# First attention phase: PE warm-up, input loads split by token group, projection banks, and memory preparation overlapped with the preceding value projections

A Trainium2 kernel in Tile, reviewed for correctness before it was run.

## The reference

~~~python
import math
import jax, jax.numpy as jnp
from jax import lax
import numpy as np
D_MODEL = 1024
BATCH = 1
SEQ = 512
DEPTH = 2
DEC_BATCH = 1
DEC_SEQ = 256
PAST_LEN = 128
N_MIXERS = 2
N_ATTN_LAYERS = (DEPTH + 1) // 2
N_FNET_LAYERS = DEPTH // 2
DA_HEADS = 8
DA_HEAD_DIM = D_MODEL // DA_HEADS // 2
ROPE_THETA = 10000.0
Q_BLOCK = 128
FNET_GROUPS = 4
FNET_GROUP_DIM = D_MODEL // FNET_GROUPS
MEM_TOKENS = 256
XA_HEADS = 4
XA_HEAD_DIM = D_MODEL // XA_HEADS
D_FF = 2816
CONV_WIDTH = 3
NORM_EPS = 1e-6
SUBLN_EPS = 1e-5
kernel_name = "hybrid_diffattn_fnet_encoder"
def rmsnorm(x, g, eps=NORM_EPS):
    xf = x.astype(jnp.float32)
    y = xf * lax.rsqrt(jnp.mean(xf * xf, axis=-1, keepdims=True) + eps)
    return (y * g.astype(jnp.float32)).astype(x.dtype)
def rope_tables(S):
    half = DA_HEAD_DIM // 2
    inv_freq = ROPE_THETA ** (-jnp.arange(0, half, dtype=jnp.float32) * 2.0 / DA_HEAD_DIM)
    ang = jnp.arange(S, dtype=jnp.float32)[:, None] * inv_freq[None, :]
    return jnp.cos(ang), jnp.sin(ang)
def apply_rope(x, cos, sin):
    half = DA_HEAD_DIM // 2
    xf = x.astype(jnp.float32)
    x1, x2 = xf[..., :half], xf[..., half:]
    c = cos[:, None, None, :]
    s = sin[:, None, None, :]
    out = jnp.concatenate([x1 * c - x2 * s, x2 * c + x1 * s], axis=-1)
    return out.astype(x.dtype)
def diff_attention(xn, w_qkv, lam_q1, lam_k1, lam_q2, lam_k2, subln_g, w_o, lambda_init, cos, sin):
    B, S, _ = xn.shape
    qkv = xn @ w_qkv
    q, k, v = jnp.split(qkv, 3, axis=-1)
    q = apply_rope(q.reshape(B, S, DA_HEADS, 2, DA_HEAD_DIM), cos, sin) * (DA_HEAD_DIM ** -0.5)
    k = apply_rope(k.reshape(B, S, DA_HEADS, 2, DA_HEAD_DIM), cos, sin)
    v = v.reshape(B, S, DA_HEADS, 2 * DA_HEAD_DIM)
    f32 = jnp.float32
    lam = (jnp.exp(jnp.sum(lam_q1.astype(f32) * lam_k1.astype(f32)))
           - jnp.exp(jnp.sum(lam_q2.astype(f32) * lam_k2.astype(f32)))
           + lambda_init)
    nb = S // Q_BLOCK
    qb = q.reshape(B, nb, Q_BLOCK, DA_HEADS, 2, DA_HEAD_DIM).transpose(1, 0, 2, 3, 4, 5)
    def block(qblk):
        s = jnp.einsum("bqhcd,bkhcd->bchqk", qblk, k).astype(f32)
        p = jax.nn.softmax(s, axis=-1)
        a = p[:, 0] - lam * p[:, 1]
        return jnp.einsum("bhqk,bkhe->bqhe", a.astype(v.dtype), v)
    o = lax.map(block, qb)
    o = o.transpose(1, 0, 2, 3, 4).reshape(B, S, DA_HEADS, 2 * DA_HEAD_DIM)
    o = rmsnorm(o, subln_g, SUBLN_EPS) * (1.0 - lambda_init)
    return o.reshape(B, S, D_MODEL) @ w_o
def fourier_mix(xn, w_in, w_out):
    B, S, _ = xn.shape
    u = (xn @ w_in).reshape(B, S, FNET_GROUPS, FNET_GROUP_DIM)
    f = jnp.fft.fft2(u.astype(jnp.float32), axes=(1, 3), norm="ortho").real
    return f.astype(xn.dtype).reshape(B, S, D_MODEL) @ w_out
def cross_attention(xn, memn, w_q, w_kv, w_o):
    B, S, _ = xn.shape
    M = memn.shape[1]
    q = (xn @ w_q).reshape(B, S, XA_HEADS, XA_HEAD_DIM) * (XA_HEAD_DIM ** -0.5)
    kv = (memn @ w_kv).reshape(B, M, 2, XA_HEADS, XA_HEAD_DIM)
    k, v = kv[:, :, 0], kv[:, :, 1]
    s = jnp.einsum("bqhd,bmhd->bhqm", q, k).astype(jnp.float32)
    p = jax.nn.softmax(s, axis=-1).astype(v.dtype)
    o = jnp.einsum("bhqm,bmhd->bqhd", p, v).reshape(B, S, D_MODEL)
    return o @ w_o
def dwconv3(h, w, b):
    hp = jnp.pad(h, ((0, 0), (1, 1), (0, 0)))
    return hp[:, :-2] * w[0] + hp[:, 1:-1] * w[1] + hp[:, 2:] * w[2] + b
def conv_glu(xn, w_up, conv_w, conv_b, w_down):
    gate, val = jnp.split(xn @ w_up, 2, axis=-1)
    gate = dwconv3(gate, conv_w, conv_b)
    return (jax.nn.gelu(gate) * val) @ w_down
def trunk(x, mem, norm_mix_g, norm_xattn_g, norm_mem_g, norm_ffn_g, final_norm_g,
          attn_w_qkv, attn_lambda_q1, attn_lambda_k1, attn_lambda_q2, attn_lambda_k2,
          attn_subln_g, attn_w_o, fnet_w_in, fnet_w_out,
          xattn_w_q, xattn_w_kv, xattn_w_o,
          ffn_w_up, ffn_conv_w, ffn_conv_b, ffn_w_down):
    S = x.shape[1]
    cos, sin = rope_tables(S)
    for i in range(DEPTH):
        h = rmsnorm(x, norm_mix_g[i])
        j = i // N_MIXERS
        if i % N_MIXERS == 0:
            lambda_init = 0.8 - 0.6 * math.exp(-0.3 * i)
            x = x + diff_attention(h, attn_w_qkv[j], attn_lambda_q1[j], attn_lambda_k1[j],
                                   attn_lambda_q2[j], attn_lambda_k2[j], attn_subln_g[j],
                                   attn_w_o[j], lambda_init, cos, sin)
        else:
            x = x + fourier_mix(h, fnet_w_in[j], fnet_w_out[j])
        x = x + cross_attention(rmsnorm(x, norm_xattn_g[i]), rmsnorm(mem, norm_mem_g[i]),
                                xattn_w_q[i], xattn_w_kv[i], xattn_w_o[i])
        x = x + conv_glu(rmsnorm(x, norm_ffn_g[i]), ffn_w_up[i], ffn_conv_w[i],
                         ffn_conv_b[i], ffn_w_down[i])
    return rmsnorm(x, final_norm_g)
def setup_inputs(seed: int = 0) -> dict:
    key = jax.random.key(seed)
    ks = jax.random.split(key, 28)
    D, F = D_MODEL, D_FF
    def w(k, shape, fan_in):
        return jax.random.normal(k, shape, jnp.float32) * (fan_in ** -0.5)
    def gain(k, shape):
        return 1.0 + 0.05 * jax.random.normal(k, shape, jnp.float32)
    return {
        "x_prompt": jax.random.normal(ks[0], (BATCH, SEQ, D), jnp.float32),
        "x_sample": jax.random.normal(ks[1], (DEC_BATCH, DEC_SEQ, D), jnp.float32),
        "mem_prompt": jax.random.normal(ks[2], (BATCH, MEM_TOKENS, D), jnp.float32),
        "mem_sample": jax.random.normal(ks[3], (DEC_BATCH, MEM_TOKENS, D), jnp.float32),
        "norm_mix_g": gain(ks[4], (DEPTH, D)),
        "norm_xattn_g": gain(ks[5], (DEPTH, D)),
        "norm_mem_g": gain(ks[6], (DEPTH, D)),
        "norm_ffn_g": gain(ks[7], (DEPTH, D)),
        "final_norm_g": gain(ks[8], (D,)),
        "attn_w_qkv": w(ks[9], (N_ATTN_LAYERS, D, 3 * D), D),
        "attn_lambda_q1": 0.1 * jax.random.normal(ks[10], (N_ATTN_LAYERS, DA_HEAD_DIM), jnp.float32),
        "attn_lambda_k1": 0.1 * jax.random.normal(ks[11], (N_ATTN_LAYERS, DA_HEAD_DIM), jnp.float32),
        "attn_lambda_q2": 0.1 * jax.random.normal(ks[12], (N_ATTN_LAYERS, DA_HEAD_DIM), jnp.float32),
        "attn_lambda_k2": 0.1 * jax.random.normal(ks[13], (N_ATTN_LAYERS, DA_HEAD_DIM), jnp.float32),
        "attn_subln_g": gain(ks[14], (N_ATTN_LAYERS, 2 * DA_HEAD_DIM)),
        "attn_w_o": w(ks[15], (N_ATTN_LAYERS, D, D), D),
        "fnet_w_in": w(ks[16], (N_FNET_LAYERS, D, D), D),
        "fnet_w_out": w(ks[17], (N_FNET_LAYERS, D, D), D),
        "xattn_w_q": w(ks[18], (DEPTH, D, D), D),
        "xattn_w_kv": w(ks[19], (DEPTH, D, 2 * D), D),
        "xattn_w_o": w(ks[20], (DEPTH, D, D), D),
        "ffn_w_up": w(ks[21], (DEPTH, D, 2 * F), D),
        "ffn_conv_w": w(ks[22], (DEPTH, CONV_WIDTH, F), CONV_WIDTH),
        "ffn_conv_b": 0.02 * jax.random.normal(ks[23], (DEPTH, F), jnp.float32),
        "ffn_w_down": w(ks[24], (DEPTH, F, D), F),
    }
def reference(x_prompt, x_sample, mem_prompt, mem_sample,
              norm_mix_g, norm_xattn_g, norm_mem_g, norm_ffn_g, final_norm_g,
              attn_w_qkv, attn_lambda_q1, attn_lambda_k1, attn_lambda_q2, attn_lambda_k2,
              attn_subln_g, attn_w_o, fnet_w_in, fnet_w_out,
              xattn_w_q, xattn_w_kv, xattn_w_o,
              ffn_w_up, ffn_conv_w, ffn_conv_b, ffn_w_down):
    weights = (norm_mix_g, norm_xattn_g, norm_mem_g, norm_ffn_g, final_norm_g,
               attn_w_qkv, attn_lambda_q1, attn_lambda_k1, attn_lambda_q2, attn_lambda_k2,
               attn_subln_g, attn_w_o, fnet_w_in, fnet_w_out,
               xattn_w_q, xattn_w_kv, xattn_w_o,
               ffn_w_up, ffn_conv_w, ffn_conv_b, ffn_w_down)
    y_prompt = trunk(x_prompt, mem_prompt, *weights)
    y_sample = trunk(x_sample, mem_sample, *weights)
    return (y_prompt, y_sample)
_drawn_inputs = setup_inputs
def setup_inputs(seed=0):
    import zlib
    import numpy as np
    out = dict(_drawn_inputs(seed))
    spreads = {}
    factors = {'norm_xattn_g': 8.0, 'norm_mem_g': 6.307, 'attn_lambda_q1': 8.0, 'ffn_conv_b': 4.632}
    for name, (base, spread) in spreads.items():
        noise = np.random.default_rng([zlib.crc32(name.encode()), seed]).standard_normal(out[name].shape)
        drawn = base * np.exp(spread * noise) if base else spread * noise
        out[name] = __import__('jax').numpy.asarray(drawn.astype(out[name].dtype))
    for name, factor in factors.items():
        out[name] = (out[name] * factor).astype(out[name].dtype)
    return out
~~~

## The kernel before

This version passed the check below.

Parts that the change does not touch are left out, as marked.

~~~python
import math
from contextlib import ExitStack, contextmanager
from itertools import chain
import concourse.bass as bass
import concourse.tile as tile
from concourse import mybir
from concourse.masks import make_identity
from concourse._compat import with_exitstack
F32 = mybir.dt.float32
F32R = mybir.dt.float32r
AF = mybir.ActivationFunctionType
ALU = mybir.AluOpType
AX = mybir.AxisListType
PSUM = bass.MemoryType.PSUM
P = 128
D = 1024
KC = D // P
SP_, SS_ = 512, 256
T = SP_ + SS_
M = 512
GROUPS = ((0, SP_), (SP_, SS_))
NTC = T // P
DFF = 2816
NFF = DFF // P
DA_HEADS = 8
XA_HEADS = 4
FG = 4
EPS = 1e-6
SUB_EPS = 1e-5
LAMBDA_INIT = 0.8 - 0.6 * math.exp(-0.3 * 0)
SPB = 5
SLICES = (1.2, 2.5, 0)
XSLICES = (1.0, 2.9, 0.6)
FF_BLOCKS = ((0, 6), (6, 12), (12, 18), (18, 22))
NB = T // 2
WRAW, WHL = 3, 4
V_MIX, V_XAT, V_MEM, V_FFN = 0, 16, 32, 48
V_FIN = 64
V_SUB = 72
V_CW = 73
V_CB = V_CW + 2 * 3 * NFF
NVEC = V_CB + 2 * NFF
FP_ = SP_ // 2 + 2
NF = FP_ + SS_ // 2 + 2
NS = 392
HALF = ((0, FP_), (FP_, NF - FP_))
MH = P + 2
NHID = MH + P
@with_exitstack
def trunk_kernel(ctx: ExitStack, tc: tile.TileContext, a: dict):
    nc = tc.nc
    f32 = lambda ap: ap.bitcast(F32)
    def move(out, in_):
        nc.sync.dma_start(out=f32(out), in_=f32(in_))
    cpool = ctx.enter_context(tc.tile_pool(name="cpool", bufs=1))
    wpool = ctx.enter_context(tc.tile_pool(name="wpool", bufs=1))
    pages = ctx.enter_context(tc.tile_pool(name="pages", bufs=1))
    small = ctx.enter_context(tc.tile_pool(name="small", bufs=1))
    ident = cpool.tile([P, P], F32, name="ident")
    make_identity(nc, ident)
    ones = cpool.tile([P, 1], F32, name="ones")
    nc.vector.memset(ones, 1.0)
    mhalf = cpool.tile([P, 4], F32, name="mhalf")
    nc.vector.memset(mhalf, -0.5)
    nc.scalar.activation(cpool.tile([P, 1], F32, name="warm"), ones, AF.Exp)
    vec = cpool.tile([P, NVEC], F32, name="vec")
    nc.sync.dma_start(out=vec, in_=a["vec"])
    def col(c, n=1):
        return vec[:, c:c + n]
    def dram(name, shape):
# ... lines 71 to 73 left out
    o_scr = dram("o_scr", [DA_HEADS, 2, P, T])
    v_scr = dram("v_scr", [2, NTC, P, D])
    xk_scr = [dram(f"xk_scr{i}", [2, KC, P, M]) for i in range(2)]
    xv_scr = [dram(f"xv_scr{i}", [2, 4, P, D]) for i in range(2)]
# ... lines 78 to 83 left out
    def banks(name, **counts):
        with tc.tile_pool(name=f"ps_{name}", bufs=1, space=PSUM, reuse_waits="tile") as pool:
            phase.append((pool, counts))
            yield
            phase.pop()
    phase = []
    def bank(tag, name):
        pool, counts = phase[-1]
        return pool.tile([P, 512], F32, tag=tag, name=name, bufs=counts[tag])
    def psg(name):
        return bank("g", name)
    def pss(name):
        return bank("s", name)
    def page(which, name, width=T):
        return pages.tile([P, 2 * NS], F32R, tag=which, name=name, bufs=16)[:, :width]
    def halves(which, name):
        return page(which, name, 2 * NS).rearrange("p (e s) -> p e s", e=2)[:, :, :NF]
    def load_w(src, k, n, name, pool_l=False, into=None, pieces=1):
        raw = wpool.tile([P, k, n], F32, tag="raw", name=f"r_{name}", bufs=WRAW)
        if into is None:
            hi = wpool.tile([P, k, n], F32R, tag="whi", name=f"h_{name}", bufs=WHL)
            lo = wpool.tile([P, k, n], F32R, tag="wlo", name=f"l_{name}", bufs=WHL)
# ... lines 106 to 114 left out
    def mm3(ps, w, x, first, last):
# ... lines 116 to 118 left out
        nc.tensor.matmul(out=ps, lhsT=wl, rhs=xh, start=False, stop=last)
    def seventh(ps, w, form, first=True):
        for p in range(4):
            wh, wl = w[0][:, p, :], w[1][:, p, :]
# ... lines 123 to 125 left out
            nc.tensor.matmul(out=ps, lhsT=wl, rhs=xh, start=False, stop=p == 3, skip_group_check=True)
    def gemm_steps(ps, w, acts, sl):
        n = len(acts)
        for kc in range(n):
            mm3(ps, (w[0][:, kc, :], w[1][:, kc, :]),
                (acts[kc][0][:, sl], acts[kc][1][:, sl]), kc == 0, kc == n - 1)
            yield 3 * (sl.stop - sl.start) / 2400
    def gemm(ps, w, acts, sl):
        for _ in gemm_steps(ps, w, acts, sl):
            pass
    def run(steps, time=1e9):
        for t in steps:
            time -= t
            if time <= 0:
                return
    def split(hi, lo, src):
        nc.scalar.copy(out=hi, in_=src)
        nc.vector.tensor_tensor(out=lo, in0=src, in1=f32(hi), op=ALU.subtract)
    def scaled_split(hi, lo, src, g):
        nc.scalar.activation(hi, src, AF.Copy, scale=g)
        nc.vector.scalar_tensor_tensor(out=lo, in0=src, scalar=g, in1=f32(hi),
                                       op0=ALU.mult, op1=ALU.subtract)
    class Stats:
        def __init__(self, name, width=T):
            self.name = name
            self.acc = small.tile([P, T], F32, tag="acc", name=f"acc_{name}", bufs=1)
            self.seen = set()
            self.rs = small.tile([P, NTC], F32, tag="rs", name=f"rs_{name}", bufs=3)
            self.n = 0
        def add(self, src, off, n, pool=None):
            self.n += 1
            sl = slice(off, off + n)
            if off not in self.seen:
                self.seen.add(off)
                nc.scalar.activation(self.acc[:, sl], src, AF.Square)
                return
            sq = (pool or small).tile([P, n if pool else 512], F32, tag="sq", name=f"sq_{self.name}{self.n}", bufs=1 if pool else 2)
            nc.scalar.activation(sq[:, :n], src, AF.Square)
            nc.gpsimd.tensor_tensor(out=self.acc[:, sl], in0=self.acc[:, sl], in1=sq[:, :n],
                                    op=ALU.add)
        def finish(self, groups=GROUPS):
            for off, n in groups:
                j0, nj = off // P, n // P
                rstd(self.rs[:, j0:j0 + nj], self.acc, off, nj, D, EPS, f"{self.name}{off}")
            return self.rs
    def rstd(out, sq, off, nj, dim, eps, name):
        pt = pss(f"pt_{name}")
        for j in range(nj):
            nc.tensor.matmul(out=pt[:, j:j + 1], lhsT=sq[:, off + j * P:off + (j + 1) * P],
                             rhs=ones, start=True, stop=True)
        ms = small.tile([P, 4], F32, tag="ms", name=f"ms_{name}", bufs=4)
        if isinstance(eps, float):
            nc.vector.tensor_scalar(out=ms[:, :nj], in0=pt[:, :nj], scalar1=1.0 / dim, scalar2=eps,
                                    op0=ALU.mult, op1=ALU.add)
        else:
            nc.vector.scalar_tensor_tensor(out=ms[:, :nj], in0=pt[:, :nj], scalar=1.0 / dim, in1=eps,
                                           op0=ALU.mult, op1=ALU.add)
        nc.gpsimd.tensor_tensor(out=out, in0=ms[:, :nj], in1=mhalf[:, :nj], op=ALU.pow)
    def bcast_rows(ps, rs, nj):
        for j in range(nj):
            nc.tensor.transpose(out=ps[:, j * P:(j + 1) * P],
                                in_=rs[:, j:j + 1].broadcast_to([P, P]), identity=ident)
    def bcast_all(rs, pool, name, groups=GROUPS, tag="rbc", bufs=1, width=T):
        rb = pool.tile([P, width], F32, tag=tag, name=name, bufs=bufs)
        for off, n in groups:
            pb = pss(f"pb_{name}{off}")
            bcast_rows(pb, rs[:, off // P:(off + n) // P], n // P)
            nc.scalar.copy(out=rb[:, off:off + n], in_=pb[:, :n])
        return rb
    def new_acts(which, name):
        return [(page(which, f"{name}h{c}"), page(which, f"{name}l{c}")) for c in range(KC)]
    def mem_prepare(pool, layer, which, rbc_m):
        acts = []
        for c in range(KC):
            t = pool.tile([P, M], F32, tag="sp", name=f"mt{layer}_{c}", bufs=SPB)
            nc.sync.dma_start(out=t, in_=a["memT"][:, c, :])
            nc.vector.scalar_tensor_tensor(out=t, in0=t, scalar=col(V_MEM + 8 * layer + c),
                                           in1=rbc_m, op0=ALU.mult, op1=ALU.mult)
            hi, lo = page(which, f"mnh{layer}_{c}")[:, :M], page(which, f"mnl{layer}_{c}")[:, :M]
            nc.scalar.copy(out=hi, in_=t)
            nc.vector.tensor_tensor(out=lo, in0=t, in1=f32(hi), op=ALU.subtract)
            acts.append((hi, lo))
        return acts
    def spill(pool, tag, bufs, ps, dst_hi, dst_lo, name, scale=None):
        n = ps.shape[-1]
        hi = pool.tile([P, 512], F32, tag=tag, name=f"sph_{name}", bufs=bufs)[:, :n].bitcast(F32R)
        lo = pool.tile([P, 512], F32, tag=tag, name=f"spl_{name}", bufs=bufs)[:, :n].bitcast(F32R)
        if scale is None:
            split(hi, lo, ps)
        else:
            scaled_split(hi, lo, ps, scale)
        move(dst_hi, hi)
        move(dst_lo, lo)
    def mem_kv(pool, layer, acts):
        blocks = ([(f"xk{layer}_{n}", [(a["xk"][layer, n], P)]) for n in range(KC)]
                  + [(f"xv{layer}_{cb}", [(a["xv"][layer, cb, h], 256) for h in range(2)]) for cb in range(4)])
        def load(b):
            name, parts = blocks[b]
            return [load_w(src, KC * P // n, n, f"{name}{i}", False) for i, (src, n) in enumerate(parts)]
        w = load(0)
        for b in range(len(blocks)):
            now, w = w, None
            if b < KC:
                w = load(b + 1) if b + 1 < KC else None
                ps = psg(f"xk{layer}_{b}")
                yield from gemm_steps(ps, now[0], acts, slice(0, M))
                spill(pool, "sp", SPB, ps, xk_scr[layer][0, b], xk_scr[layer][1, b], f"k{layer}_{b}")
                w = w or load(b + 1)
                continue
            cb = b - KC
            cs = slice(cb * 256, (cb + 1) * 256)
            for mc in range(4):
                ps = psg(f"xv{layer}_{cb}{mc}")
                yield from token_major(ps[:, :256], acts, mc, now)
                spill(pool, "sp", SPB, ps[:, :256], xv_scr[layer][0, mc, :, cs], xv_scr[layer][1, mc, :, cs],
                      f"v{layer}_{cb}{mc}")
            if b + 1 < len(blocks):
                w = load(b + 1)
    def token_major(ps, acts, tcn, w2):
        ts = slice(tcn * P, (tcn + 1) * P)
        for kc in range(KC):
            wh, wl = w2[kc // 4]
            xh, xl = acts[kc]
            nc.tensor.matmul(out=ps, lhsT=xh[:, ts], rhs=wh[:, kc % 4, :], start=kc == 0, stop=False)
            nc.tensor.matmul(out=ps, lhsT=xh[:, ts], rhs=wl[:, kc % 4, :], start=False, stop=False)
            nc.tensor.matmul(out=ps, lhsT=xl[:, ts], rhs=wh[:, kc % 4, :], start=False,
                             stop=kc == KC - 1)
            yield 3 * 256 / 2400
    def residual(new, name, weights, acts, x_src, x_dst, each):
        tiles = []
        for n in range(KC):
            w = load_w(weights(n), KC, P, f"{name}w{n}")
            x = new(f"{name}x{n}")
            nc.sync.dma_start(out=x, in_=x_src(n))
            for off, ln in GROUPS:
                sl = slice(off, off + ln)
                ps = psg(f"{name}{n}_{off}")
                gemm(ps[:, :ln], w, acts, sl)
                nc.vector.tensor_tensor(out=x[:, sl], in0=ps[:, :ln], in1=x[:, sl], op=ALU.add)
                each(n, x, off, ln)
            if x_dst is not None:
                nc.sync.dma_start(out=x_dst[n], in_=x)
            tiles.append(x)
        return tiles
    def feed(stats, acts, gcol):
        def each(n, xn, off, ln):
            sl = slice(off, off + ln)
            scaled_split(acts[n][0][:, sl], acts[n][1][:, sl], xn[:, sl], col(gcol + n))
            stats.add(xn[:, sl], off, ln)
        return each
    def cross_attention(layer, acts, finish, pq, po, units=()):
        with tc.tile_pool(name=f"xa{layer}", bufs=1, reuse_waits="tile") as pool:
            q = new_acts(pq, f"xq{layer}")
            o = new_acts(po, f"xo{layer}")
            def query(n):
                w = load_w(a["xq"][layer, n], KC, P, f"xq{layer}_{n}")
                for off, ln in GROUPS:
                    sl = slice(off, off + ln)
                    ps = psg(f"xq{layer}_{n}_{off}")
                    yield from gemm_steps(ps[:, :ln], w, acts, sl)
                    split(q[n][0][:, sl], q[n][1][:, sl], ps[:, :ln])
            run(query(0))
            rs16 = pool.tile([P, NTC], F32, name=f"rs16_{layer}")
            nc.vector.tensor_scalar(out=rs16, in0=finish(), scalar1=1.0 / 16.0, scalar2=None, op0=ALU.mult)
            run(query(1))
            def load_head(h):
                kt, vt = [], []
                for i in range(2):
                    t = pool.tile([P, 2, M], F32R, tag=f"kt{i}", name=f"kt{layer}_{h}{i}", bufs=2)
                    move(t, xk_scr[layer][i, 2 * h:2 * h + 2].rearrange("c p m -> p c m"))
                    kt.append(t)
                    t = pool.tile([P, 4, 256], F32R, tag=f"vt{i}", name=f"vt{layer}_{h}{i}", bufs=2)
                    move(t, xv_scr[layer][i, :, :, h * 256:(h + 1) * 256].rearrange("c p e -> p c e"))
                    vt.append(t)
                return kt, vt
            def softmax(h, u, kt):
                nm = f"{layer}_{h}{u}"
                m0 = 0 if u < 2 else 256
                sc = bank("c", f"xs{nm}").rearrange("p (c m) -> p c m", c=2)
# ... lines 305 to 312 left out
                mx = pool.tile([P, 2], F32, tag="mx", name=f"mx{nm}", bufs=3)
# ... lines 314 to 316 left out
                p = pool.tile([P, 2, 256], F32, tag="p", name=f"p{nm}", bufs=3)
                sm = pool.tile([P, 2], F32, tag="sm", name=f"sm{nm}", bufs=3)
# ... lines 319 to 327 left out
            def transposed(h, u, p):
# ... lines 329 to 334 left out
                ph = pool.tile([P, 2, 256], F32R, tag="ph", name=f"ph{nm}", bufs=2)
                pl = pool.tile([P, 2, 256], F32R, tag="pl", name=f"pl{nm}", bufs=2)
# ... lines 337 to 374 left out
    class Forms:
        def __init__(self, layer, p_alt, p_in, xe):
            src = ([page(p_alt, f"bf{layer}_{i}") for i in range(16)] + xe
                   + [page(p_in, f"bf{layer}_{i}") for i in range(26, 28)])
            self.hi, self.lo, self.late = src[0::2], src[1::2], src[26:]
        def slot(self, pair, i):
            return (pair * 3 + i // 2, i % 2) if i < 6 else (12 + pair // 2, pair % 2)
        def form(self, i):
# ... lines 383 to 387 left out
        def feed(self, pool, stats, gcol, side):
            f, last = {}, {}
            def each(n, xn, off, ln):
# ... lines 391 to 395 left out
                if n % 2 == 0:
                    f[pair] = pool.tile([P, 8, NB], F32, tag="F", name=f"F{gcol}_{pair}", bufs=2)
# ... lines 398 to 415 left out
    def ffn(layer, pool, forms, extra, hidp, finish, x_keep, make_last):
        hs_buf = []
        for i in range(2):
            hb = pool.tile([P, T + 3], F32, name=f"hs{layer}{i}")
# ... lines 420 to 422 left out
        B = [forms.form(i) for i in range(7)]
# ... lines 424 to 427 left out
        def halves_of(tag, name, src):
            n = src.shape[1]
            hi = wpool.tile([P, n, P], F32R, tag="whi", name=f"h_{name}", bufs=WHL)
            lo = wpool.tile([P, n, P], F32R, tag="wlo", name=f"l_{name}", bufs=WHL)
            split(hi, lo, src)
            return hi, lo
        def prepare(j):
            nm = f"{layer}_{j}"
            rg = wpool.tile([P, KC, P], F32, tag="raw", name=f"r_g{nm}", bufs=WRAW)
            rv = wpool.tile([P, KC, P], F32, tag="raw", name=f"r_v{nm}", bufs=WRAW)
# ... lines 438 to 441 left out
            w = {}
            def put(names, pair):
                for i, k in enumerate(names):
                    w[k] = [t[:, i * h:(i + 1) * h, :] for t in pair]
            put(("A11", "A12"), halves_of("g", f"A{nm}", rg))
            s23 = pool.tile([P, KC, P], F32, tag="S", name=f"s23{nm}", bufs=2)
            s14 = pool.tile([P, KC, P], F32, tag="S", name=f"s14{nm}", bufs=2)
# ... lines 449 to 456 left out
        def small_tile(tag, name, width, bufs):
            return pool.tile([P, width], F32, tag=tag, name=f"{name}{layer}", bufs=bufs)
# ... lines 459 to 515 left out
        def down(n, w, j0, j1, x, off, ln, last, each, ps=None):
# ... lines 517 to 526 left out
            nc.gpsimd.tensor_tensor(out=x[:, sl], in0=x[:, sl], in1=t[:, :ln], op=ALU.add)
        def load(n, j0, j1, into=None):
            return load_w(a["down"][layer, n][:, j0:j1, :], j1 - j0, P, f"d{layer}_{j0}{n}", into=into)
        units[0] = prepare(0)
        first_half(0)
        for b, (j0, j1) in enumerate(FF_BLOCKS):
            last = b == len(FF_BLOCKS) - 1
            for j in range(j0 + (b > 0), j1 + (not last)):
# ... lines 535 to 538 left out
                close(j)
            if not last:
                for n in range(KC):
                    w = load(n, j0, j1)
                    x = small_tile("xs", f"xs{b}{n}", T, 2)
                    nc.sync.dma_start(out=x, in_=x_keep[n])
                    for off, ln in GROUPS:
                        down(n, w, j0, j1, x, off, ln, False, None)
                    nc.sync.dma_start(out=x_keep[n], in_=x)
                continue
            xr = [extra(f"xr{n}_", F32) for n in range(KC)]
# ... lines 550 to 552 left out
            for n in range(KC):
                nc.sync.dma_start(out=xr[n], in_=x_keep[n])
                ws.append(load(n, j0, j1, None if n < 4 else spare[n - 4]))
            order = ("s", "s", "b1", "b1", "b2", "b3", "b2", "b3")
            hids = [hid(j) for j in range(j0, j1)]
            for off, ln in GROUPS:
                sl = slice(off, off + ln)
                ps = [None] * KC
                early = 6 if off == 0 else 0
                for part in (0, 1):
                    for n in range(KC):
                        k0, k1 = (0, j1 - j0 - 1) if part == 0 else (j1 - j0 - 1, j1 - j0)
                        if n >= early:
                            if part == 0:
                                continue
                            k0 = 0
                        if ps[n] is None:
                            ps[n] = bank(order[n], f"fd{layer}_{j0}{n}_{off}")
                        for k in range(k0, k1):
                            mm3(ps[n][:, :ln], (ws[n][0][:, k, :], ws[n][1][:, k, :]),
                                [t[:, sl] for t in hids[k]], k == 0, k == j1 - j0 - 1)
                        if part:
                            down(n, ws[n], j0, j1, xr[n], off, ln, True, each, ps[n])
            return done()
    nlam = cpool.tile([P, 1], F32, name="nlam")
    gsub = cpool.tile([P, 1], F32, name="gsub")
    nc.vector.tensor_scalar(out=gsub, in0=col(V_SUB), scalar1=1.0 - LAMBDA_INIT, scalar2=None, op0=ALU.mult)
    acts_a = new_acts("pa", "xa")
    a_banks = ExitStack()
    a_banks.enter_context(banks("a", g=3, c=3, s=2))
    with tc.tile_pool(name="a", bufs=1, reuse_waits="tile") as pool:
        def load_x(c):
            t = f32(page("pb", f"xc{c}"))
            nc.sync.dma_start(out=t, in_=a["xT"][:, c, :])
            return t
        xs = [load_x(0)]
        w_first = [load_w(a["qk"][0, 0, 0], KC, P, "q0a", pieces=2)]
        xs += [load_x(c) for c in (1, 2)]
        w_first.append(load_w(a["qk"][0, 0, 1], KC, P, "q0b"))
        xs += [load_x(c) for c in range(3, KC)]
        for c in range(KC):
            for off, ln in GROUPS:
                sl = slice(off, off + ln)
                scaled_split(acts_a[c][0][:, sl], acts_a[c][1][:, sl], xs[c][:, sl], col(V_MIX + c))
        st = Stats("x0")
        for c in range(KC):
            for off, ln in GROUPS:
                st.add(xs[c][:, off:off + ln], off, ln)
        lamv = pool.tile([P, 512], F32, tag="t1", name="lamv", bufs=2)[:, :256].rearrange("p (k d) -> p k d", k=4)
        nc.sync.dma_start(out=lamv, in_=a["lam"].broadcast_to([P, 4, 64]))
        lprod = pool.tile([P, 512], F32, tag="t2", name="lprod", bufs=2)[:, :128].rearrange("p (k d) -> p k d", k=2)
        lsum = pool.tile([P, 2], F32, name="lsum")
        nc.vector.tensor_tensor(out=lprod, in0=lamv[:, 0:2], in1=lamv[:, 2:4], op=ALU.mult)
        nc.vector.reduce_sum(out=lsum, in_=lprod, axis=AX.X)
        nc.scalar.activation(lsum, lsum, AF.Exp)
        nc.vector.tensor_tensor(out=nlam, in0=lsum[:, 1:2], in1=lsum[:, 0:1], op=ALU.subtract)
        nc.vector.tensor_scalar(out=nlam, in0=nlam, scalar1=LAMBDA_INIT, scalar2=None, op0=ALU.subtract)
        cs = pool.tile([P, 2, SP_], F32, name="cs")
        nc.sync.dma_start(out=cs, in_=a["rope"])
        csk = pool.tile([P, 2, T], F32, name="csk")
        rs0 = st.rs
        rs8 = cpool.tile([P, NTC], F32, name="rs8")
        def key_tables():
            st.finish()
            nc.vector.tensor_scalar(out=rs8, in0=rs0, scalar1=1.0 / 8.0, scalar2=None, op0=ALU.mult)
            rbc0 = bcast_all(rs0, pool, "rbc0", tag="rot", bufs=4)
            for i in range(2):
                for off, ln in GROUPS:
                    nc.vector.tensor_tensor(out=csk[:, i, off:off + ln], in0=cs[:, i, :ln],
                                            in1=rbc0[:, off:off + ln], op=ALU.mult)
        def project(hp, isk, w=None):
            nm = f"{'k' if isk else 'q'}{hp}"
            wa, wb = w or [load_w(a["qk"][hp, isk, i], KC, P, f"{nm}{i}", hp > 0) for i in range(2)]
            outs = [[pool.tile([P, T], F32R, tag="rot", name=f"rot{nm}{i}{j}", bufs=4) for j in range(2)]
                    for i in range(2)]
            for off, ln in GROUPS:
                sl = slice(off, off + ln)
                pa, pb = psg(f"pa{nm}{off}"), psg(f"pb{nm}{off}")
                yield from gemm_steps(pa[:, :ln], wa, acts_a, sl)
                yield from gemm_steps(pb[:, :ln], wb, acts_a, sl)
                if isk and hp == 0 and off == 0:
                    key_tables()
                cc, ss = (csk[:, 0, sl], csk[:, 1, sl]) if isk else (cs[:, 0, :ln], cs[:, 1, :ln])
                for i, (u, v, op) in enumerate(((pa, pb, ALU.subtract), (pb, pa, ALU.add))):
                    t1 = pool.tile([P, 512], F32, tag="t1", name=f"t1{nm}{off}{i}", bufs=2)
                    t2 = pool.tile([P, 512], F32, tag="t2", name=f"t2{nm}{off}{i}", bufs=2)
                    nc.vector.tensor_tensor(out=t1[:, :ln], in0=u[:, :ln], in1=cc, op=ALU.mult)
                    nc.vector.tensor_tensor(out=t2[:, :ln], in0=v[:, :ln], in1=ss, op=ALU.mult)
                    nc.gpsimd.tensor_tensor(out=t1[:, :ln], in0=t1[:, :ln], in1=t2[:, :ln], op=op)
                    split(outs[i][0][:, sl], outs[i][1][:, sl], t1[:, :ln])
            scr = k_scr if isk else q_scr
            for i in range(2):
                for j in range(2):
                    for hh in range(2):
                        move(scr[2 * hp + hh, j, i], outs[i][j][64 * hh:64 * hh + 64, :])
        def project_v(cb):
            w2 = [load_w(a["v"][cb, h], 4, 256, f"v{cb}{h}") for h in range(2)]
            for tcn in range(NTC):
                ps = psg(f"v{cb}{tcn}")
                yield from token_major(ps[:, :256], acts_a, tcn, w2)
                sl = slice(cb * 256, (cb + 1) * 256)
                spill(pool, "sp", SPB, ps[:, :256], v_scr[0, tcn, :, sl], v_scr[1, tcn, :, sl], f"v{cb}{tcn}",
                      scale=rs0[:, tcn:tcn + 1])
        def memory(layer, which):
            rbm = psg(f"rbm{layer}")
            bcast_rows(rbm, rsm, M // P)
            yield from mem_kv(pool, layer, mem_prepare(pool, layer, which, rbm))
        run(project(0, 0, w_first))
        run(project(0, 1))
        run(project_v(0))
        stm = Stats("mem")
        for c in range(KC):
            raw = pool.tile([P, M], F32, tag="sp", name=f"mst{c}", bufs=SPB)
            nc.sync.dma_start(out=raw, in_=a["memT"][:, c, :])
            stm.add(raw, 0, M)
        for hp in (1, 2):
            run(project(hp, 0))
            run(project(hp, 1))
            run(project_v(hp))
        rsm = stm.finish(((0, M),))
        fill = chain(project(3, 0), project(3, 1), project_v(3), memory(0, "pa"), memory(1, "pa"))
        def load_head(h):
            kst, qh_, ql_, vh = [], [], [], []
            for c in range(2):
                t = page("pb", f"kst{h}{c}")
                move(t, k_scr[h].rearrange("j i (r c) t -> c (j i r) t", c=2)[c])
                kst.append(t)
                for j, lst in ((0, qh_), (1, ql_)):
                    t = page("pb", f"qst{h}{c}{j}")
                    for r in range(2):
                        move(t[64 * r:64 * r + 64, :],
                             q_scr[h, j].rearrange("i (r c) t -> c (i r) t", c=2)[c])
                    lst.append(t)
            for j in range(2):
                t = page("pb", f"vh{h}{j}").rearrange("p (c e) -> p c e", c=NTC)
                move(t, v_scr[j, :, :, h * P:(h + 1) * P].rearrange("c p e -> p c e"))
                vh.append(t)
            return kst, qh_, ql_, vh
        def softmax(h, u, qc, sm, kst, qh_, ql_):
            k0, nk = (0, SP_) if u < 2 else (SP_, SS_)
            tq = 2 * u + qc
            nm = f"{h}_{tq}"
            ts = slice(tq * P, (tq + 1) * P)
            p = pool.tile([P, 2, 512], F32, tag="p", name=f"p{nm}", bufs=2)
            mx = pool.tile([P, 2], F32, tag="mx", name=f"mx{nm}", bufs=3)
            rt = pool.tile([P, 1], F32, tag="rt", name=f"rt{nm}", bufs=3)
            scs = []
            for c in range(2):
                sc = bank("c", f"sc{nm}{c}")
                ks = kst[c][:, k0:k0 + nk]
                nc.tensor.matmul(out=sc[:, :nk], lhsT=qh_[c][:, ts], rhs=ks, start=True, stop=False)
                nc.tensor.matmul(out=sc[:, :nk], lhsT=ql_[c][:, ts], rhs=ks, start=False, stop=True)
                nc.vector.reduce_max(out=mx[:, c:c + 1], in_=sc[:, :nk], axis=AX.X)
                scs.append(sc)
            nc.vector.tensor_scalar(out=mx, in0=mx, scalar1=rs8[:, tq:tq + 1], scalar2=-1.0,
                                    op0=ALU.mult, op1=ALU.mult)
            for c in range(2):
                nc.scalar.activation(p[:, c, :nk], scs[c][:, :nk], AF.Exp, bias=mx[:, c:c + 1],
                                     scale=rs8[:, tq:tq + 1], accum_out=sm[:, c, qc:qc + 1])
            nc.vector.reciprocal(out=rt, in_=sm[:, 1, qc:qc + 1])
            nc.vector.tensor_scalar(out=rt, in0=rt, scalar1=sm[:, 0, qc:qc + 1], scalar2=nlam[:, 0:1],
                                    op0=ALU.mult, op1=ALU.mult)
            nc.vector.tensor_scalar(out=p[:, 1, :nk], in0=p[:, 1, :nk], scalar1=rt[:, 0:1], scalar2=None,
                                    op0=ALU.mult)
            nc.gpsimd.tensor_tensor(out=p[:, 0, :nk], in0=p[:, 0, :nk], in1=p[:, 1, :nk], op=ALU.add)
            return p
        def transposed(h, u, qc, p, aT):
            nkc = (SP_ if u < 2 else SS_) // P
            tp = pss(f"tp{h}{u}{qc}")
            for kc in range(nkc):
                nc.tensor.transpose(out=tp[:, kc * P:(kc + 1) * P], in_=p[:, 0, kc * P:(kc + 1) * P],
                                    identity=ident)
# ... lines 725 to 727 left out
        def values(h, u, aT, vh):
# ... lines 729 to 733 left out
            osb = pool.tile([P, 256], F32, tag="osb", name=f"osb{h}{u}", bufs=2)
            nc.scalar.copy(out=osb, in_=av)
            osq = small.tile([P, 512], F32, tag="sq", name=f"osq{h}{u}", bufs=2)[:, :256]
            nc.scalar.activation(osq, osb, AF.Square)
            return osb, osq
        def sub_norm(h, u, sm, osq):
            ro = pool.tile([P, 2], F32, tag="ro", name=f"ro{h}{u}", bufs=2)
            e = pool.tile([P, 2], F32, tag="e", name=f"e{h}{u}", bufs=2)
# ... lines 742 to 745 left out
        def normed(h, u, ro, osb):
# ... lines 747 to 754 left out
            parts = [pool.tile([P, 256], F32R, tag="ot", name=f"ot{h}{u}{j}", bufs=4) for j in range(2)]
# ... lines 756 to 761 left out
        for i in range(len(tiles) + 2):
            if i < len(tiles):
                h, u, qc = tiles[i]
                if h not in heads:
                    heads[h] = load_head(h)
                    if h == DA_HEADS - 1:
                        late[h] = [pool.tile([P, T], F32R, tag="rot", name=f"oa{h}{j}", bufs=4) for j in range(2)]
                if not qc:
                    sums[h, u] = pool.tile([P, 2, 2], F32, tag="sm", name=f"sm{h}{u}", bufs=4)
# ... lines 771 to 775 left out
            if 1 <= i <= len(tiles):
                h, u, qc = tiles[i - 1]
                if not qc:
                    aTs[h, u] = [pool.tile([P, 4, 256], F32R, tag=f"aT{j}", name=f"aT{h}{u}{j}", bufs=2)
# ... lines 780 to 797 left out
        residual(lambda name: f32(pool.tile([P, T], F32R, tag="rot", name=name, bufs=4)), "oa_", lambda n: a["o"][n],
                 o_a, lambda n: a["xT"][:, n, :], x_scr[1], feed(st, acts, V_XAT))
    a_banks.close()
    FIRST = ((0, 0), (0, 1), (1, 0), (1, 1), (2, 0))
# ... lines 802 to 814 left out
    def fold_weights(pool, units):
# ... lines 816 to 820 left out
        def tile_(tag, name, dtype=F32):
            return pool.tile([P, KC // 2, P], dtype, tag=tag, name=f"{tag}{name}", bufs=1)
# ... lines 823 to 845 left out
    def attend_and_feed(layer, acts, finish, x_in, p_in, p_alt, make_last):
        with banks(f"xa{layer}", g=4, c=2, s=2):
            units = [] if layer else fold_units()
            o = cross_attention(layer, acts, finish, p_alt, p_in, units[:12])
            outer = ffn_pools[layer].enter_context(tc.tile_pool(name=f"ffo{layer}", bufs=1, reuse_waits="tile"))
            extra = lambda name, dtype=F32R: outer.tile([P, T], dtype, tag="xe", name=f"{name}{layer}", bufs=10)
# ... lines 852 to 854 left out
            with tc.tile_pool(name=f"xo{layer}", bufs=1, reuse_waits="tile") as pool:
                side = fold_weights(pool, units[12:])
                residual(lambda name: pool.tile([P, T], F32, tag="xr", name=name, bufs=3), f"ob{layer}_",
# ... lines 858 to 860 left out
        with ffn_pools[layer], banks(f"ffn{layer}", b1=2, b2=2, b3=2, s=2):
            pool = ffn_pools[layer].enter_context(tc.tile_pool(name=f"ffn{layer}", bufs=1, reuse_waits="tile"))
# ... lines 863 to 865 left out
    def load_first(b):
        w = [wpool.tile([P, KC, P], F32R, tag=t, name=f"fi{b}{t}", bufs=WHL) for t in ("whi", "wlo")]
# ... lines 868 to 870 left out
    def into_mixer(pool, xr):
        st = Stats("x3")
        acts = [[halves("pb", f"x3{p}{c}") for p in "hl"] for c in range(KC)]
        gs = [cpool.tile([P, KC], F32, name=f"gs{off}") for off, _ in GROUPS]
# ... lines 875 to 898 left out
        def fold(i, c):
            off, ln = GROUPS[i]
            h0, hn = HALF[i]
            t = pool.tile([P, T + 1], F32, tag="c", name=f"xm{i}{c}", bufs=2)[:, :SP_ + 1]
# ... lines 903 to 905 left out
            eo = pool.tile([P, T], F32, tag="v", name=f"eo{i}{c}", bufs=2)
# ... lines 907 to 915 left out
    with banks("fnet", g=4, s=4):
        with tc.tile_pool(name="fnet", bufs=1, reuse_waits="tile") as pool:
            def load_out(n):
                hi, lo = [wpool.tile([P, 2, FG, P], F32R, tag=t, name=f"fo_{t}{n}", bufs=WHL) for t in ("whi", "wlo")]
                raw = wpool.tile([P, 2, FG, P], F32, tag="raw", name=f"fo_r{n}", bufs=WRAW)
# ... lines 921 to 923 left out
            def parts(shape, name):
                return [pool.tile(shape, F32R, name=f"{name}{i}") for i in "hl"]
            ab = parts([P, NTC // 2, FG, NHID], "ab")
            fny = pool.tile([P, NF], F32R, name="fny")
            nc.gpsimd.memset(f32(fny), 0.0)
            wny = pool.tile([P, D], F32R, name="wny")
            def table(name, shape):
                raw = pool.tile([P] + shape, F32, tag="tr", name=f"{name}r", bufs=2)
# ... lines 932 to 935 left out
            def exact(name, shape):
                raw = pool.tile(shape, F32, tag="tr", name=f"{name}r", bufs=2)
                nc.sync.dma_start(out=raw, in_=a[name])
                t = pool.tile(shape, F32R, name=name)
# ... lines 940 to 956 left out
            ready[FIRST[4]] = load_first(4)
            def step(h0, hn, kc, g, i, w, ps):
                mm3(ps[:, h0:h0 + hn], (w[0][:, kc, :], w[1][:, kc, :]),
                    [t[:, i, h0:h0 + hn] for t in acts3[kc]], kc == 0, kc == KC - 1)
# ... lines 961 to 972 left out
            raw = pool.tile([P, KC, 36], F32, tag="tr", name="nywr", bufs=2)
# ... lines 974 to 976 left out
            uny = pool.tile([P, NF], F32R, name="uny")
# ... lines 978 to 985 left out
            raw = wpool.tile([P, D], F32, tag="raw", name="wnyr", bufs=WRAW)
# ... lines 987 to 1051 left out
            for n in range(KC):
# ... lines 1053 to 1064 left out
                ev = pool.tile([P, NF], F32, tag="ev", name=f"ev{n}", bufs=2)
# ... lines 1066 to 1106 left out
def _constants(np):
# ... lines 1108 to 1111 left out
    rope = np.stack([np.tile(np.repeat(t.T, 2, 0), (2, 1)) for t in (np.cos(ang), np.sin(ang))], axis=1)
# ... lines 1113 to 1172 left out
def kernel(**inputs):
# ... lines 1174 to 1178 left out
    for name, v in _layout(np, inputs).items():
        arrays[f"in_{name}"] = v
        args[name] = nc.dram_tensor(f"in_{name}", v.shape, mybir.dt.from_np(v.dtype), kind="ExternalInput").ap()
    args["yT"] = nc.dram_tensor("out_yT", (P, KC, T), F32, kind="ExternalOutput").ap()
# ... lines 1183 to 1188 left out
~~~

## The change

The change aims to keep TensorE busy at the start of the kernel and at two seams in the fill work behind attention. Dummy identity matmuls warm the array, `x` arrives one token group at a time, and the early rotary projections use an idle score bank for their second product. Memory preparation becomes a `Memory` object whose loads and scaling run during the last value projection. Its high and low pages are laid out chunk by chunk as the previous activations are read for the last time, and the next weights are requested early through `next(then)`.

~~~diff
--- before.py
+++ after.py
@@ -33,8 +33,9 @@
 XSLICES = (1.0, 2.9, 0.6)
 FF_BLOCKS = ((0, 6), (6, 12), (12, 18), (18, 22))
 NB = T // 2
 WRAW, WHL = 3, 4
+WARM = 16
 V_MIX, V_XAT, V_MEM, V_FFN = 0, 16, 32, 48
 V_FIN = 64
 V_SUB = 72
 V_CW = 73
@@ -193,20 +194,29 @@
             nc.scalar.copy(out=rb[:, off:off + n], in_=pb[:, :n])
         return rb
     def new_acts(which, name):
         return [(page(which, f"{name}h{c}"), page(which, f"{name}l{c}")) for c in range(KC)]
-    def mem_prepare(pool, layer, which, rbc_m):
-        acts = []
-        for c in range(KC):
-            t = pool.tile([P, M], F32, tag="sp", name=f"mt{layer}_{c}", bufs=SPB)
-            nc.sync.dma_start(out=t, in_=a["memT"][:, c, :])
-            nc.vector.scalar_tensor_tensor(out=t, in0=t, scalar=col(V_MEM + 8 * layer + c),
-                                           in1=rbc_m, op0=ALU.mult, op1=ALU.mult)
-            hi, lo = page(which, f"mnh{layer}_{c}")[:, :M], page(which, f"mnl{layer}_{c}")[:, :M]
-            nc.scalar.copy(out=hi, in_=t)
-            nc.vector.tensor_tensor(out=lo, in0=t, in1=f32(hi), op=ALU.subtract)
-            acts.append((hi, lo))
-        return acts
+    class Memory:
+        def __init__(self, pool, layer, which):
+            self.pool, self.layer, self.which = pool, layer, which
+            self.acts = []
+        def load(self, rs):
+            self.rbc = psg(f"rbm{self.layer}")
+            bcast_rows(self.rbc, rs, M // P)
+            self.ts = []
+            for c in range(KC):
+                tag, bufs = ("rot", 4) if c < 4 else (f"t{1 + c % 2}", 2)
+                t = self.pool.tile([P, T if c < 4 else M], F32, tag=tag, name=f"mt{self.layer}_{c}", bufs=bufs)[:, :M]
+                nc.sync.dma_start(out=t, in_=a["memT"][:, c, :])
+                self.ts.append(t)
+        def scale(self, cs):
+            for c in cs:
+                nc.vector.scalar_tensor_tensor(out=self.ts[c], in0=self.ts[c], scalar=col(V_MEM + 8 * self.layer + c),
+                                               in1=self.rbc, op0=ALU.mult, op1=ALU.mult)
+        def lay_out(self, c):
+            pair = [page(self.which, f"mn{p}{self.layer}_{c}")[:, :M] for p in "hl"]
+            split(*pair, self.ts[c])
+            self.acts.append(pair)
     def spill(pool, tag, bufs, ps, dst_hi, dst_lo, name, scale=None):
         n = ps.shape[-1]
         hi = pool.tile([P, 512], F32, tag=tag, name=f"sph_{name}", bufs=bufs)[:, :n].bitcast(F32R)
         lo = pool.tile([P, 512], F32, tag=tag, name=f"spl_{name}", bufs=bufs)[:, :n].bitcast(F32R)
@@ -215,15 +225,17 @@
         else:
             scaled_split(hi, lo, ps, scale)
         move(dst_hi, hi)
         move(dst_lo, lo)
-    def mem_kv(pool, layer, acts):
+    def mem_kv(pool, layer, mem, rsm, follow=None):
         blocks = ([(f"xk{layer}_{n}", [(a["xk"][layer, n], P)]) for n in range(KC)]
                   + [(f"xv{layer}_{cb}", [(a["xv"][layer, cb, h], 256) for h in range(2)]) for cb in range(4)])
         def load(b):
             name, parts = blocks[b]
             return [load_w(src, KC * P // n, n, f"{name}{i}", False) for i, (src, n) in enumerate(parts)]
         w = load(0)
+        yield 0.0
+        acts = mem.acts
         for b in range(len(blocks)):
             now, w = w, None
             if b < KC:
                 w = load(b + 1) if b + 1 < KC else None
@@ -233,24 +245,47 @@
                 w = w or load(b + 1)
                 continue
             cb = b - KC
             cs = slice(cb * 256, (cb + 1) * 256)
-            for mc in range(4):
-                ps = psg(f"xv{layer}_{cb}{mc}")
-                yield from token_major(ps[:, :256], acts, mc, now)
+            def store(mc, ps):
                 spill(pool, "sp", SPB, ps[:, :256], xv_scr[layer][0, mc, :, cs], xv_scr[layer][1, mc, :, cs],
                       f"v{layer}_{cb}{mc}")
+            if follow is not None and cb == 3:
+                follow[0].load(rsm)
+            yield from columns(f"xv{layer}_{cb}", range(4), acts, now, store, follow if cb == 3 else None)
             if b + 1 < len(blocks):
                 w = load(b + 1)
+    def columns(name, tiles, acts, w2, store, follow=None):
+        tiles = list(tiles)
+        n = len(tiles) - 2 * (follow is not None)
+        for i, tcn in enumerate(tiles[:n]):
+            if follow is not None:
+                follow[0].scale(range(i * KC // n, (i + 1) * KC // n))
+            ps = psg(f"{name}{tcn}")
+            yield from token_major(ps[:, :256], acts, tcn, w2)
+            store(tcn, ps)
+        if follow is None:
+            return
+        mem, then = follow
+        next(then)
+        pair = [(tcn, psg(f"{name}{tcn}")) for tcn in tiles[n:]]
+        for kc in range(KC):
+            for tcn, ps in pair:
+                token_chunk(ps[:, :256], acts, tcn, w2, kc)
+                yield 3 * 256 / 2400
+            mem.lay_out(kc)
+        for tcn, ps in pair:
+            store(tcn, ps)
+    def token_chunk(ps, acts, tcn, w2, kc):
+        ts = slice(tcn * P, (tcn + 1) * P)
+        wh, wl = w2[kc // 4]
+        xh, xl = acts[kc]
+        nc.tensor.matmul(out=ps, lhsT=xh[:, ts], rhs=wh[:, kc % 4, :], start=kc == 0, stop=False)
+        nc.tensor.matmul(out=ps, lhsT=xh[:, ts], rhs=wl[:, kc % 4, :], start=False, stop=False)
+        nc.tensor.matmul(out=ps, lhsT=xl[:, ts], rhs=wh[:, kc % 4, :], start=False, stop=kc == KC - 1)
     def token_major(ps, acts, tcn, w2):
-        ts = slice(tcn * P, (tcn + 1) * P)
         for kc in range(KC):
-            wh, wl = w2[kc // 4]
-            xh, xl = acts[kc]
-            nc.tensor.matmul(out=ps, lhsT=xh[:, ts], rhs=wh[:, kc % 4, :], start=kc == 0, stop=False)
-            nc.tensor.matmul(out=ps, lhsT=xh[:, ts], rhs=wl[:, kc % 4, :], start=False, stop=False)
-            nc.tensor.matmul(out=ps, lhsT=xl[:, ts], rhs=wh[:, kc % 4, :], start=False,
-                             stop=kc == KC - 1)
+            token_chunk(ps, acts, tcn, w2, kc)
             yield 3 * 256 / 2400
     def residual(new, name, weights, acts, x_src, x_dst, each):
         tiles = []
         for n in range(KC):
@@ -580,24 +615,30 @@
     acts_a = new_acts("pa", "xa")
     a_banks = ExitStack()
     a_banks.enter_context(banks("a", g=3, c=3, s=2))
     with tc.tile_pool(name="a", bufs=1, reuse_waits="tile") as pool:
-        def load_x(c):
-            t = f32(page("pb", f"xc{c}"))
-            nc.sync.dma_start(out=t, in_=a["xT"][:, c, :])
-            return t
-        xs = [load_x(0)]
+        xs = [f32(page("pb", f"xc{c}")) for c in range(KC)]
+        def load_x(c, off, ln):
+            nc.sync.dma_start(out=xs[c][:, off:off + ln], in_=a["xT"][:, c, off:off + ln])
+        warm = bank("c", "warm_up")
+        for i in range(WARM):
+            nc.tensor.matmul(out=warm[:, :P], lhsT=ident, rhs=ident, start=True, stop=True)
+        load_x(0, *GROUPS[0])
         w_first = [load_w(a["qk"][0, 0, 0], KC, P, "q0a", pieces=2)]
-        xs += [load_x(c) for c in (1, 2)]
+        for c in (1, 2):
+            load_x(c, *GROUPS[0])
         w_first.append(load_w(a["qk"][0, 0, 1], KC, P, "q0b"))
-        xs += [load_x(c) for c in range(3, KC)]
+        for c in range(3, KC):
+            load_x(c, *GROUPS[0])
         for c in range(KC):
-            for off, ln in GROUPS:
+            load_x(c, *GROUPS[1])
+        for off, ln in GROUPS:
+            for c in range(KC):
                 sl = slice(off, off + ln)
                 scaled_split(acts_a[c][0][:, sl], acts_a[c][1][:, sl], xs[c][:, sl], col(V_MIX + c))
         st = Stats("x0")
-        for c in range(KC):
-            for off, ln in GROUPS:
+        for off, ln in GROUPS:
+            for c in range(KC):
                 st.add(xs[c][:, off:off + ln], off, ln)
         lamv = pool.tile([P, 512], F32, tag="t1", name="lamv", bufs=2)[:, :256].rearrange("p (k d) -> p k d", k=4)
         nc.sync.dma_start(out=lamv, in_=a["lam"].broadcast_to([P, 4, 64]))
         lprod = pool.tile([P, 512], F32, tag="t2", name="lprod", bufs=2)[:, :128].rearrange("p (k d) -> p k d", k=2)
@@ -626,9 +667,9 @@
             outs = [[pool.tile([P, T], F32R, tag="rot", name=f"rot{nm}{i}{j}", bufs=4) for j in range(2)]
                     for i in range(2)]
             for off, ln in GROUPS:
                 sl = slice(off, off + ln)
-                pa, pb = psg(f"pa{nm}{off}"), psg(f"pb{nm}{off}")
+                pa, pb = psg(f"pa{nm}{off}"), bank("c" if hp < 3 else "g", f"pb{nm}{off}")
                 yield from gemm_steps(pa[:, :ln], wa, acts_a, sl)
                 yield from gemm_steps(pb[:, :ln], wb, acts_a, sl)
                 if isk and hp == 0 and off == 0:
                     key_tables()
@@ -644,20 +685,17 @@
             for i in range(2):
                 for j in range(2):
                     for hh in range(2):
                         move(scr[2 * hp + hh, j, i], outs[i][j][64 * hh:64 * hh + 64, :])
-        def project_v(cb):
+        def project_v(cb, follow=None):
             w2 = [load_w(a["v"][cb, h], 4, 256, f"v{cb}{h}") for h in range(2)]
-            for tcn in range(NTC):
-                ps = psg(f"v{cb}{tcn}")
-                yield from token_major(ps[:, :256], acts_a, tcn, w2)
-                sl = slice(cb * 256, (cb + 1) * 256)
+            sl = slice(cb * 256, (cb + 1) * 256)
+            def store(tcn, ps):
                 spill(pool, "sp", SPB, ps[:, :256], v_scr[0, tcn, :, sl], v_scr[1, tcn, :, sl], f"v{cb}{tcn}",
                       scale=rs0[:, tcn:tcn + 1])
-        def memory(layer, which):
-            rbm = psg(f"rbm{layer}")
-            bcast_rows(rbm, rsm, M // P)
-            yield from mem_kv(pool, layer, mem_prepare(pool, layer, which, rbm))
+            if follow is not None:
+                follow[0].load(rsm)
+            yield from columns(f"v{cb}", range(NTC), acts_a, w2, store, follow)
         run(project(0, 0, w_first))
         run(project(0, 1))
         run(project_v(0))
         stm = Stats("mem")
@@ -669,9 +707,12 @@
             run(project(hp, 0))
             run(project(hp, 1))
             run(project_v(hp))
         rsm = stm.finish(((0, M),))
-        fill = chain(project(3, 0), project(3, 1), project_v(3), memory(0, "pa"), memory(1, "pa"))
+        mems = [Memory(pool, layer, "pa") for layer in range(2)]
+        kv1 = mem_kv(pool, 1, mems[1], rsm)
+        kv0 = mem_kv(pool, 0, mems[0], rsm, (mems[1], kv1))
+        fill = chain(project(3, 0), project(3, 1), project_v(3, (mems[0], kv0)), kv0, kv1)
         def load_head(h):
             kst, qh_, ql_, vh = [], [], [], []
             for c in range(2):
                 t = page("pb", f"kst{h}{c}")
~~~

## The check

The check is the build for the chip, then a run in the instruction-level simulator with its race detector on. The run must end, and the outputs must be finite and agree with the reference within bounds. The ways it can end:

A. it passes
B. a data race: two accesses to the same memory (SBUF, PSUM or DRAM) that nothing orders, a PSUM bank conflict among them
C. a semaphore race: a wait that different increments can meet, or an increment or clear that is not ordered with a wait and can change what the wait sees
D. deadlock or hang: instructions wait on each other for ever, whether the build finds the cycle, the simulator stops, or the run times out
E. NaN or inf turns up in an output or on the way
F. wrong values: finite, but they differ from the reference by more than the check allows
G. a read of memory that was never written or still holds another tile's data, or an access out of bounds
H. the build refuses the kernel: no space, an operand or instruction that the hardware rules do not allow, or a check of the builder such as low-precision accumulation
I. the chip stops the program with an error

## The review, before the run

**"pa" pages (16 slots), the tightest place.** `acts_a` fills all 16. `mem.lay_out(kc)` asks for two more pages right after both `pair` tiles have run `token_chunk(..., kc)`. Live pages at that point are 2(7-kc) old and 2(kc+1) new, which is 16. The earlier tiles and both `project(3, …)` precede it in the chain, so nothing later reads `acts_a[kc]`. The same count holds at `cb == 3` of `kv0`, the last reader of `mems[0].acts`. Tile orders each page write after the old matmul reads.

**"rot", "t1", "t2".** `Memory.load` takes all four "rot" slots and both slots of each of "t1" and "t2". It holds them across yields, until `lay_out(0..7)`. Any other first write to these tags inside that window would wait for a `lay_out`, and would close a cycle if that `lay_out` depended on it.
- Before the window, the outputs of `project(3, 1)` are released by moves that precede the load in the code. `mems[1].load` comes after every `lay_out` of `mems[0]`.
- "t1" and "t2" appear only in `lamv`, `lprod` and `project`. The visible attention tiles use p, mx, rt, osb, sq, ro, e, ot, sm and aT.
- `late[h]` takes two "rot" slots for head 7 and keeps them until the output projection. `mems[1]` should be laid out before then, so that the two do not compete for the four slots.

**Working out that last point.** One `project` costs 15.36 us and `project_v` 15.36. A `mem_kv` costs 40.96 for keys and 40.96 for values. `mems[1].load` therefore falls at 46.08 + 40.96 + 30.72 = 117.76 us of fill, and its last `lay_out` at about 128. `SLICES` gives at least 3.7 us per tile if its entries are spent once per trip, and 3.84 or more after rounding up to whole steps. The window then closes near tile 30 to 35. Head 7 begins at tile 42. The loop lines that spend `SLICES` are not shown; a rate below about 3.05 us per tile would leave the window open when head 7 begins. At four-odd microseconds over 48 tiles the fill totals about 200, close to its full 210, which supports the per-trip reading. This place deserves the least trust.

**PSUM "g" (3).** `rbc` lives from `load` to the last `scale`. With n = 4, `scale` covers 0–2, 2–4, 4–6 and 6–8; with n = 2, it covers 0–4 and 4–8. All eight chunks are scaled before `pair` opens. At most `rbc` plus one product is live, then two products. One bank stays free, as when `project(3)` holds `pa` and `pb`.

**PSUM "c" (3).** `warm_up` is never read, so only its own matmuls hold it. `pb` uses "c" only for `hp < 3`, which runs before the score tiles. `hp == 3` stays on "g" while attention owns "c".

**Accumulation groups.** The two `pair` products interleave in different banks. Each has `start=kc == 0` and `stop=kc == KC - 1`. The Trainium skill's PSUM page limits clearing by a first matmul to its own bank, so neither group disturbs the other.

**Weights.** At `next(then)`, two "whi"/"wlo" pairs are live and a third is added; `WHL` is 4. `next` stops at `yield 0.0`, before `acts` is used. The chain later resumes the same generator, after all eight pairs have been appended. `kv0` advances `kv1`, a different generator, so there is no re-entry.

**Input loads.** Each `xs[c]` receives two DMAs to disjoint columns, and each consumer reads one group. `Stats.seen` is keyed by `off`, so the first square still initialises each half of `acc`. The order over `c` within a group is unchanged.

**Shapes and dtypes.** The `[P, T]` tiles sliced to M fit "rot", and `[P, M]` matches the 512-column "t1"/"t2". F32 in "rot" has a precedent in `rbc0`. `split(*pair, self.ts[c])` performs the same two operations as before. No tag or bank is added, so space does not grow.

**Numerics.** The products, gains (`V_MEM + 8 * layer + c`) and kc order per output are unchanged. `rsm` is finished before either `load`.

**Semaphores.** All of them are Tile's; the change writes none.

Chances: A 0.78, B 0.02, C 0.01, D 0.09, E 0.01, F 0.03, G 0.02, H 0.03, I 0.01.

Forecast: A

## The result

The version passed the check. It also gave the right result on a Trainium2 chip.

## Which parts matter

Each of these was run through the same check:

- the change without its part at lines 584 to 594 (from `def load_x(c):`) of the kernel before: passed the check

## Why

The version passed. A run with the change's part at lines 584 to 594 of the kernel before left out passed too. So the rest does not depend on the warm-up matmuls or on the loads split by token group. The runs do not separate the remaining parts from each other. What follows for them is read from the code.

**Pages.** "pa" has 16 slots and `acts_a` fills them. In `columns`, both `pair` products run `token_chunk(ps[:, :256], acts, tcn, w2, kc)` before `mem.lay_out(kc)` asks for two pages. The old chunk kc then has no later reader in code order, so its two slots can be released.

The chain order is what makes this true. Suppose `project_v(3, …)` stood before `project(3, 1)` (not run). `lay_out(0)` would come first in code and wait for pages of `acts_a`. The last readers of those pages, the matmuls of `project(3, 1)`, would come later. That projection also needs "t1", "t2" and "rot" slots, which the memory tiles keep until their `lay_out`. The waits would close a cycle.

**Borrowed slots.** `Memory.load` uses four "rot" slots and both slots of "t1" and "t2". In the printed code the other users of "t1" and "t2" come earlier, and `mems[1].load` follows every `lay_out` of `mems[0]`. `late[h]` also takes two "rot" slots, at head 7. By the step costs, `mems[1]` is laid out after about 128 us of fill. If the entries of `SLICES` are spent once per tile, each attention tile takes at least 3.84 us of fill; at that rate the point is near tile 33, and head 7 begins at tile 42. The lines that spend `SLICES` are left out, so the pass shows that the order works here, not how much margin it has.

**Scaling.** `range(i * KC // n, (i + 1) * KC // n)` uses the count without the last two tiles. With n = 4 and n = 2 it covers all eight chunks before `pair` opens. With `len(tiles)` as the divisor (not run), the six-tile case would leave chunks 5 to 7 unscaled, and the four-tile case chunks 4 to 7. The values would be finite and wrong.

**PSUM.** `rbc` holds one of three "g" banks until the last `scale`, and in code order the two products open together after it. Each has its own bank and its own `start=kc == 0`, so interleaving them does not mix their sums. `pb` borrows "c" only while `hp < 3`, before the attention scores need that tag.

**Early weight request.** `next(then)` must stop after `w = load(0)`, and `yield 0.0` makes it do so. Without that yield (not run), the generator would go on while `mem.acts` is still empty. `gemm_steps` would issue no matmul and `spill` would read a bank nothing had written. In the value blocks `acts[kc]` would then fail in Python. One more weight pair beside the two live ones fits `WHL` = 4.

**Input halves.** The two loads of each `xs[c]` write disjoint columns, and each split or square reads one group. `Stats.add` decides the first write per `off`, so reordering the loops still initialises both halves of `acc`, with the same order over c.

The evidence does not settle the timing gain, the slack of the "rot" window, or how other values of `SLICES` would behave.

## On a chip

The simulator pass says nothing about whether 16 warm-up matmuls bring the array to its full clock: the Trainium skill's TensorE page says the clock gate follows activity in a free-running window of about 3.4 us, so the effect varies from run to run. The chip run settled the values, but no timing is shown.

## The review in hindsight

The review forecast A and was right. The deciding step was counting live slots at the hand-over, "2(7-kc) old and 2(kc+1) new, which is 16", together with the check that no stage later in the chain reads `acts_a`.

It also found a resource with a far-off competitor, the "rot" slots that `late[h]` takes, and put numbers on it from the printed step costs: 117.76 us to open and about 128 us to close, against tile 42. It said openly that the lines spending `SLICES` were not printed and that this place deserved the least trust, and it kept 0.09 on deadlock.

The `next(then)` paragraph notes that it "stops at `yield 0.0`, before `acts` is used", which is the right point. It could have added what that yield prevents: a key block with no matmul, followed by a spill of an unwritten bank.

## What to carry to other kernels

When new tiles take over the slots of tiles still in use, list the last reader of each old tile in code order and check that it comes before the first write of the tile that takes its slot. When idle tags are borrowed across generator yields, find every other first write to those tags and work out, from the step costs and the lines that spend them, which side of the window it falls on. When a generator is advanced early, check what it touches before its first yield.
